# A change to a kernel

A Trainium2 kernel in Tile for eight cores. Each change is traced through the code before it is run; then its result is given, and at the end why.

## The inputs

From the reference program:

~~~python
D_MODEL = 1024
BATCH = 1
SEQ = 512
DEPTH = 2
GRID_W = 64
CTX_LEN = 256
EPS = 1e-6
N_MOD = 6
POOL_GROUPS = 4
POOL_GDIM = D_MODEL // 16
POOL_DIM = POOL_GROUPS * POOL_GDIM
POOL_WINDOWS = (2, 4, 8, 16)
SSD_HEADS = 4
SSD_HEAD_DIM = 64
SSD_INNER = SSD_HEADS * SSD_HEAD_DIM
SSD_GROUPS = 2
SSD_STATE = 64
SSD_CONV = 5
SSD_CHUNK = 128
SSD_DIRS = 2
SSD_XBC = SSD_INNER + 2 * SSD_GROUPS * SSD_STATE
SSD_PROJ = SSD_INNER + SSD_XBC + SSD_DIRS * SSD_HEADS
ATTN_HEADS = 4
ATTN_KV_HEADS = 2
HEAD_DIM = 128
ATTN_REP = ATTN_HEADS // ATTN_KV_HEADS
ATTN_DIM = ATTN_HEADS * HEAD_DIM
KV_DIM = ATTN_KV_HEADS * HEAD_DIM
ATTN_PROJ = ATTN_DIM + 2 * KV_DIM
Q_BLOCK = 128
ROPE_THETA = 10000.0
D_MIX = POOL_DIM + SSD_INNER + ATTN_DIM
D_IN = POOL_DIM + SSD_PROJ + ATTN_PROJ
D_FF = -(-(8 * D_MODEL) // (3 * 256)) * 256
kernel_name = 'hybrid_pool_ssd_gqa_dit_block'
_drawn_inputs = setup_float32
def setup_float32(seed: int = 0) -> dict:
    key = jax.random.key(0)
    ks = jax.random.split(key, 24)
    f32 = jnp.float32
    def nrm(k, shape, scale):
        return jax.random.normal(k, shape, f32) * scale
    dt0 = jnp.exp(jax.random.uniform(ks[13], (DEPTH, SSD_DIRS, SSD_HEADS), f32, math.log(1e-3), math.log(1e-1)))
    return {
        'x': nrm(ks[0], (BATCH, SEQ, D_MODEL), 1.0),
        'c': nrm(ks[1], (BATCH, D_MODEL), 1.0),
        'ctx': nrm(ks[2], (BATCH, CTX_LEN, D_MODEL), 1.0),
        'c_ctx': nrm(ks[3], (D_MODEL,), 1.0),
        'norm1_w': 1.0 + nrm(ks[4], (DEPTH, D_MODEL), 0.05),
        'norm2_w': 1.0 + nrm(ks[5], (DEPTH, D_MODEL), 0.05),
        'w_mod': nrm(ks[6], (DEPTH, D_MODEL, N_MOD * D_MODEL), 0.5 * D_MODEL ** -0.5),
        'b_mod': nrm(ks[7], (DEPTH, N_MOD * D_MODEL), 0.02),
        'w_in': nrm(ks[8], (DEPTH, D_MODEL, D_IN), D_MODEL ** -0.5),
        'pool_w': nrm(ks[9], (DEPTH, POOL_GROUPS, POOL_GDIM, POOL_GDIM), POOL_GDIM ** -0.5),
        'pool_scale': 1.0 + nrm(ks[10], (DEPTH, POOL_DIM), 0.1),
        'conv_w': nrm(ks[11], (DEPTH, SSD_CONV, SSD_XBC), SSD_CONV ** -0.5),
        'conv_b': nrm(ks[12], (DEPTH, SSD_XBC), 0.02),
        'dt_bias': dt0 + jnp.log(-jnp.expm1(-dt0)),
        'a_log': jnp.log(jax.random.uniform(ks[14], (DEPTH, SSD_DIRS, SSD_HEADS), f32, 1.0, 16.0)),
        'd_skip': 1.0 + nrm(ks[15], (DEPTH, SSD_DIRS, SSD_HEADS), 0.1),
        'ssd_norm_w': 1.0 + nrm(ks[16], (DEPTH, SSD_INNER), 0.05),
        'q_norm_w': 1.0 + nrm(ks[17], (DEPTH, HEAD_DIM), 0.05),
        'k_norm_w': 1.0 + nrm(ks[18], (DEPTH, HEAD_DIM), 0.05),
        'w_out': nrm(ks[19], (DEPTH, D_MIX, D_MODEL), D_MIX ** -0.5),
        'w1': nrm(ks[20], (DEPTH, D_MODEL, D_FF), D_MODEL ** -0.5),
        'w3': nrm(ks[21], (DEPTH, D_MODEL, D_FF), D_MODEL ** -0.5),
        'w2': nrm(ks[22], (DEPTH, D_FF, D_MODEL), D_FF ** -0.5),
    }
def setup_float32(seed=0):
    import zlib
    import numpy as np
    out = dict(_drawn_inputs(seed))
    spreads = {}
    factors = {'ctx': 4.852,
     'norm1_w': 3.055,
     'pool_scale': 2.761,
     'conv_b': 8.0,
     'd_skip': 8.0,
     'ssd_norm_w': 5.096,
     'q_norm_w': 8.0,
     'k_norm_w': 8.0}
    for name, (base, spread) in spreads.items():
        noise = np.random.default_rng([zlib.crc32(name.encode()), seed]).standard_normal(out[name].shape)
        drawn = base * np.exp(spread * noise) if base else spread * noise
        out[name] = jnp.asarray(drawn.astype(out[name].dtype))
    for name, factor in factors.items():
        out[name] = (out[name] * factor).astype(out[name].dtype)
    return out
def setup_inputs():
    return {k: jnp.asarray(v).astype(jnp.bfloat16) for k, v in setup_float32(0).items()}
~~~

## The kernel

This version passes the check below. Parts that the changes do not touch are left out, as marked.

~~~python
import numpy as np
import ml_dtypes
import concourse.bass as bass
from concourse import mybir
BF = mybir.dt.bfloat16
F32 = mybir.dt.float32
AF = mybir.ActivationFunctionType
OP = mybir.AluOpType
AX = mybir.AxisListType
GRP = [list(range(8))]
EPS = 1e-6
NEG = -1.0e30
TB_TRI, TB_SELC, TB_POOL = 0, 128, 256
TB_N = 256 + 480
# ... lines 15 to 34 left out
def _tables():
    tb = np.zeros((8, 128, TB_N), np.float32)
# ... lines 37 to 94 left out
def kernel(tc, ins, outs):
    nc = tc.nc
    pe, dve, act, gp, sp = nc.tensor, nc.vector, nc.scalar, nc.gpsimd, nc.sync
# ... lines 98 to 103 left out
    with contextlib.ExitStack() as es:
        cpool = es.enter_context(tc.sbuf_pool(name="const", bufs=1))
        wp = es.enter_context(tc.sbuf_pool(name="weights", bufs=1))
        ap_ = es.enter_context(tc.sbuf_pool(name="acts", bufs=1))
        tp = es.enter_context(tc.sbuf_pool(name="tmp", bufs=2))
        ps = es.enter_context(tc.psum_pool(name="psum", bufs=4))
        def psS(shape, dt=F32, tag="s", bufs=4):
            return ps.tile(shape, dt, name=tag, tag=tag, bufs=bufs)
        def psB(shape, dt=F32):
            return ps.tile(shape, dt, name="b", tag="b", bufs=2)
# ... lines 114 to 123 left out
        chain, depth, hold = [], [4], [None]
# ... lines 125 to 134 left out
        ident = cpool.tile([128, 128], BF, name="ident")
        ones = cpool.tile([128, 128], BF, name="ones")
# ... lines 137 to 159 left out
        def wpieces(l, nm):
            dct, c0, c1 = {"wxb": (wxb, 512, 1032), "wkv": (wkv, 1544, 2056), "wq": (wq, 1032, 1544), "wpz": (wpz, 0, 512)}[nm]
# ... lines 162 to 170 left out
        tb = cpool.tile([128, TB_N], BF, name="tb")
        hv = cpool.tile([128, 3, 16], BF, name="hv")
        cwl = []
        for (c0, n, off) in ((0, 64, bass.ds(hs_r * 64, 64)), (64, 64, bass.ds(g_r * 64 + 256, 64)), (128, 128, slice(384, 512))):
# ... lines 175 to 204 left out
        def load_wo(l, part=3):
            if l not in wo:
                wo[l] = wp.tile([128, 8, 1024], BF, name="wo", tag="wo")
            W = ins["w_out"][l]
            if part & 1:
                stream(out=wo[l][0:64, 0:4], in_=W[0:256].rearrange("(j r) n -> r j n", r=64))
                stream(out=wo[l][64:128, 0:4], in_=W[256:512].rearrange("(j r) n -> r j n", r=64))
            if part & 2:
                stream(out=wo[l][:, 4:6], in_=W[512:768].rearrange("(j r) n -> r j n", r=128))
                stream(out=wo[l][:, 6:8], in_=W[768:1024].rearrange("(j r) n -> r j n", r=128))
# ... lines 215 to 221 left out
        def load_w2(l):
            w2[l] = wp.tile([128, 3, 1024], BF, name="w2", tag="w2")
            stream(out=w2[l][:, 0:2], in_=ins["w2"][l, 0:256].rearrange("(j r) n -> r j n", r=128))
            stream(out=w2[l][0:96, 2], in_=ins["w2"][l, 256:352])
# ... lines 226 to 246 left out
        def mod_mm(l, t0, t1, nm):
            n = t1 - t0
            p = psS([128, n, 4])
            for t in range(t0, t1):
                pe.matmul(p[:, t - t0], wmod[l][:, t * 128:(t + 1) * 128], sc4[:].rearrange("p a b -> p (a b)"),
                          start=True, stop=True)
            snd0 = tp.tile([128, n, 2], F32, name="mods0")
            dve.tensor_copy(snd0[:], p[:, :, 0:2])
            snd = cpool.tile([128, n, 2], F32, name=f"mods{nm}")
            i = dve.tensor_tensor(snd[:], snd0[:], p[:, :, 2:4], OP.add)
            modp[l, t0] = snd
            return i
        def mod_ex(l, t0, t1):
            n = t1 - t0
            snd = modp[l, t0]
            rcv = cpool.tile([128, 8, n * 2], F32, name="modr", tag="modr")
            with tc.collective(replica_groups=GRP, shared_outs=[rcv[:]], sems=1) as cc:
                cc.remote_dma_broadcast_einops(rcv[:], snd[:].rearrange("p a b -> p (a b)"), remote_sem=cc.sems[0],
                                               repeat="R p f -> S p R f")
                cc.wait_inc(cc.sems[0], 16, acquire=[rcv[:]])
# ... lines 267 to 273 left out
        AS = {}
        def mod_as(l, which):
            sc = mod[l][:, (1 + 3 * which) * 8:(2 + 3 * which) * 8]
            A = cpool.tile([128, 8, 2], F32, name=f"A{l}{which}")
# ... lines 278 to 347 left out
        def fin_k(T1, H, h, kk, rs, S, dst):
            ks = slice(4 * kk, 4 * kk + 4)
            t1 = T1[:, ks, h * H:(h + 1) * H]
            dve.tensor_tensor(t1, t1, rs.unsqueeze(1).to_broadcast([128, 4, H]), OP.mult)
            for ci, a0, a1 in [(0, 0, 32)] + ([(1, 32, 48)] if H == 48 else []):
                dve.tensor_tensor(dst[:, ks, a0:a1], t1[:, :, a0:a1], S[:, ks, ci].unsqueeze(2).to_broadcast([128, 4, a1 - a0]), OP.add)
        def new_t1():
            return tp.tile([128, 8, 96], F32, name="t1", bufs=1)
        C6, S6, cw, cbias, hsel, scol, ncA, pscl = {}, {}, {}, {}, {}, {}, {}, {}
        def layer_consts(l):
            c2 = cpool.tile([96, 2, 128], F32, name="c2", tag="c2")
            s2 = cpool.tile([96, 2, 128], F32, name="s2", tag="s2")
            cos = tf[0:96, TF_COS:TF_COS + 128]
            sin = tf[0:96, TF_SIN:TF_SIN + 128].rearrange("p (a f t) -> p a f t", a=2, f=2)
            for j in range(2):
                w = qkw[:, j, l]
                gp.tensor_tensor(c2[:, j], cos, w, OP.mult)
                for hf in range(2):
                    w_ = w.rearrange("p (a f t) -> p a f t", a=2, f=2)[:, :, 1 - hf]
                    gp.tensor_tensor(s2[:, j].rearrange("p (a f t) -> p a f t", a=2, f=2)[:, :, hf], sin[:, :, hf], w_, OP.mult)
            C6[l], S6[l] = c2, s2
        def conv_consts(l):
            pcw = psS([128, 16], BF)
            pe.transpose(pcw[:, 0:6], cwst[0:6, l, 0:128], ident[0:6, 0:6])
            pe.transpose(pcw[:, 8:14], cwst[0:6, l, 128:256], ident[0:6, 0:6])
            cwc = cpool.tile([128, 16], F32, name=f"cwc{l}")
            cwb = cpool.tile([128, 2], BF, name=f"cwb{l}")
            cbs = cpool.tile([128, 2], F32, name=f"cbs{l}")
# ... lines 376 to 379 left out
            def pe_part():
                pcb = psS([128, 1])
                pe.matmul(pcb[:], tb[:, TB_SELC:TB_SELC + 128], cwb[:, 0:1], start=True, stop=True)
                return pcb
            def dve_part(pcb):
                cwm = cpool.tile([128, 2, 5, 128], BF, name="cwm", tag="cwm")
                for k in range(5):
                    (gp if l else dve).tensor_scalar(cwm[:, 0, k], ident[:], cwc[:, k:k + 1], None, OP.mult)
                for k in range(5):
                    (gp if l else dve).tensor_scalar(cwm[:, 1, k], tb[:, TB_SELC:TB_SELC + 128], cwc[:, 8 + k:9 + k], None, OP.mult)
                cw[l], cbias[l] = cwm, cbs
                hm = tp.tile([128, 3, 8], F32, name="hm")
                dve.tensor_tensor(hm[:], hv[:, :, l * 8:(l + 1) * 8],
                                  tf[:, TF_OHB:TF_OHB + 8].unsqueeze(1).to_broadcast([128, 3, 8]), OP.mult)
                h3 = cpool.tile([128, 3], F32, name=f"h3{l}")
                dve.tensor_reduce(h3[:], hm[:], axis=AX.X, op=OP.add)
                hsel[l] = h3
                dve.tensor_copy(cbs[:, 1:2], pcb[:])
            def act_part():
                ea = cpool.tile([128, 1], F32, name=f"ea{l}")
                act.activation(ea[:], hsel[l][:, 1:2], AF.Exp)
                ncA[l] = ea
            return pe_part, dve_part, act_part
        def fold_consts():
            p = psS([128, 80], BF)
            for l in range(2):
                pe.transpose(p[:, 4 * l:4 * l + 4], psc[0:4, l], ident[0:4, 0:4])
            pe.transpose(p[:, 16:80], vst[0:64, 1], ident[0:64, 0:64])
            sc_ = cpool.tile([128, 8], F32, name="scol")
            dve.tensor_copy(sc_[:], p[:, 0:8])
            psl = cpool.tile([64, 8], F32, name="psl")
            dve.tensor_copy(psl[:], p[0:64, 0:8])
            for l in range(2):
                scol[l] = sc_[:, 4 * l:4 * l + 4]
                pscl[l] = psl[:, 4 * l:4 * l + 4]
            vec_cols(1, p[:, 16:80])
        xpad = ap_.tile([128, 2, 776], BF, name="xpad")
        gp.memset(xpad[:], 0.0)
        P_all = ap_.tile([128, 3, 8, 96], BF, name="P_all")
        gp.memset(P_all[:, 2], 0.0)
        nones = cpool.tile([128, 128], BF, name="nones")
        p3 = cpool.tile([128, 6, 128], BF, name="p3")
        gp.memset(p3[:], 0.0)
        gp.memset(nones[:], -1.0)
        Pst = ap_.tile([128, 6, 64], F32, name="Pst")
        gp.memset(Pst[:], 0.0)
        ysrc = ap_.tile([64, 8, 96], BF, name="ysrc")
        gp.memset(ysrc[:], 0.0)
# ... lines 428 to 444 left out
        for l in range(2):
            last = l == 1
            A, S = AS[l, 0]
            if l == 0:
                for kk in range(2):
                    pre_k(xsT, 96, T1, None, kk, A)
                for kk in range(2):
                    ks = slice(4 * kk, 4 * kk + 4)
                    t1 = T1[:, ks]
                    dve.tensor_tensor(t1, t1, rs0[:].unsqueeze(1).to_broadcast([128, 4, 96]), OP.mult)
                    for ci, a0, a1 in ((0, 0, 32), (1, 32, 48)):
                        v = t1.rearrange("p k (h t) -> p k h t", h=2)[:, :, :, a0:a1]
                        dve.tensor_tensor(v, v, S[:, ks, ci].unsqueeze(2).unsqueeze(3).to_broadcast([128, 4, 2, a1 - a0]), OP.add)
                    act.copy(hi[:, ks], t1)
                    gp.tensor_tensor(lo[:, ks], t1, hi[:, ks], OP.subtract)
            dts = ap_.tile([96, 8], F32, name="dts")
            W = wxb[l]
            if l == 0:
                xBs = ap_.tile([128, 8, 96], BF, name="xBs")
                Cs = ap_.tile([128, 96], BF, name="Cs")
                pxx = psS([128, 2, 96])
                pbc = psS([128, 2, 96])
                pcd = psS([128, 104])
# ... lines 468 to 475 left out
            if l == 0:
                xd = xBs[:].rearrange("p (j m d) t -> p j m d t", j=2, m=2)
                for m in range(2):
                    dve.tensor_copy(xd[0:64, :, m], pxx[64 * m:64 * m + 64].unsqueeze(2).to_broadcast([64, 2, 2, 96]))
                    xe = act.copy(xBs[64:128, 4 * m:4 * m + 4], pbc[64 * m:64 * m + 64, 0].unsqueeze(1).to_broadcast([64, 4, 96]))
# ... lines 481 to 498 left out
            with tc.collective(replica_groups=GRP, shared_outs=[xBr[:], Cr[:], dtr[:]], sems=3) as cc:
                s0, s1, s2 = cc.sems
                cc.remote_dma_broadcast_einops(xBr[:], xBs[:], remote_sem=s0, rearrange="R p S f -> S p R f")
                cc.remote_dma_broadcast_einops(Cr[:], Cs[:], remote_sem=s1, repeat="R p f -> S p R f")
                cc.remote_dma_broadcast_einops(dtr[:], dts[:], remote_sem=s2, repeat="R p f -> S p R f")
                cc.wait_inc(s2, 16, acquire=[dtr[:]])
                cc.wait_inc(s0, 16, acquire=[xBr[:]])
                cc.wait_inc(s1, 16, acquire=[Cr[:]])
# ... lines 507 to 509 left out
            nh = len(hls)
            def proj(o, p, w, c0, c1, ks=range(8)):
                for k in ks:
                    pe.matmul(o, p[:, k], w[:, k, c0:c1], start=(k == 0 and p is hi), stop=(k == 7 and p is hls[-1]))
            sm = lambda nm, dt=F32, n=6: tp.tile([128, n], dt, name=nm, bufs=1)
            pq = psS([96, 512])
# ... lines 516 to 521 left out
            pk = psS([96, 256])
            for p in hls:
                proj(pk[:], p, wkv[l], 0, 256)
            for j, src in enumerate((xBr, Cr)):
                v = src[:].rearrange("p r (h t) -> p (r h) t", h=2)
                gp.tensor_copy(xpad[:, j, 2:514].rearrange("p (a t) -> p a t", t=32), v[:, :, 0:32])
                gp.tensor_copy(xpad[:, j, 518:774].rearrange("p (a t) -> p a t", t=16), v[:, :, 32:48])
# ... lines 529 to 536 left out
            def rope(eng, h0, n, src):
# ... lines 538 to 540 left out
                eng.tensor_tensor(r1[:], src, C6[l][:, j].unsqueeze(1).to_broadcast([96, n, 128]), OP.mult)
                s5 = S6[l][:, j].rearrange("p (a f t) -> p a f t", a=2, f=2)
                for hf in range(2):
                    eng.tensor_tensor(v5(r2[:])[:, :, :, hf], v5(src)[:, :, :, 1 - hf],
                                      s5[:, :, hf].unsqueeze(1).to_broadcast([96, n, 2, 32]), OP.mult)
                yield
                eng.tensor_tensor(r1[:], r1[:], r2[:], OP.add)
                yield
                rkb = rk[:, h0:h0 + n].unsqueeze(2).to_broadcast([96, n, 128])
                if HL[l]:
                    dve.tensor_tensor(r2[:], r1[:], rkb, OP.mult)
# ... lines 552 to 554 left out
                else:
                    dve.tensor_tensor(qkh[:, h0:h0 + n], r1[:], rkb, OP.mult)
                    yield
                yield
            hold[0] = act.copy(qcp[:], pq[:].rearrange("p (h c) -> p h c", c=128))
            if l == 1:
                load_w13(l, 0)
                load_w13(l, 1)
                load_w2(l)
            hold[0] = None
# ... lines 565 to 567 left out
            act.copy(kcp[:], pk[:].rearrange("p (h c) -> p h c", c=128))
# ... lines 569 to 573 left out
            rkk = rope(gp, 4, 2, kcp[:])
            next(rkk)
            next(rkk)
            pv_ = psS([96, 256])
# ... lines 578 to 580 left out
            act.copy(tms[:, :, 0:128].rearrange("p (v r) c -> p v r c", v=2),
                     pv_[:].rearrange("p (v c) -> p v c", v=2).unsqueeze(2).to_broadcast([96, 2, 4, 128]))
            dto = tp.tile([96, 8, 8], F32, name="dto", bufs=1)
            dtt = tp.tile([96, 8], F32, name="dtt", bufs=1)
            dve.tensor_tensor(dto[:], dtr[:], tf[0:96, TF_OHB:TF_OHB + 8].unsqueeze(1).to_broadcast([96, 8, 8]), OP.mult)
            dve.tensor_reduce(dtt[:], dto[:], axis=AX.X, op=OP.add)
            pdt = psS([128, 6])
# ... lines 588 to 595 left out
            vdt, ab, ex, ln, dt_, a_ = sm("vdt"), sm("abd"), sm("exd"), sm("lnd"), sm("dtd"), sm("ad")
            dve.tensor_scalar(vdt[:], pdt[:], hsel[l][:, 0:1], None, OP.add)
            dve.scalar_tensor_tensor(ab[:], vdt[:], -1.0, vdt[:], OP.mult, OP.max)
            act.activation(ex[:], ab[:], AF.Exp, scale=-1.0)
            act.activation(ln[:], ex[:], AF.Ln, bias=1.0)
            next(rq)
            dve.scalar_tensor_tensor(dt_[:], vdt[:], 0.0, ln[:], OP.max, OP.add)
            dve.tensor_scalar(a_[:], dt_[:], ncA[l][:, 0:1], -1.0, OP.mult, OP.mult)
            next(rkk)
            next(rkk)
            def conv(j, pc, part):
                c0, o, n = ((0, 0, 512), (512, 516, 256))[part]
                for k in range(5):
                    pe.matmul(pc[:, c0:c0 + n], cw[l][:, j, k], xpad[:, j, o + k:o + k + n], start=(k == 0), stop=(k == 4))
            pcX = psB([128, 1024])
            conv(0, pcX, 0)
            conv(0, pcX, 1)
            atq = ap_.tile([128, 8, 48 * nh], BF, name="atq", tag="u1")
            atk = [ap_.tile([128, 8, 96], BF, name=f"atk{j}") for j in range(nh)]
            def tr_q(j):
                pTq = psS([128, 4, 96], BF)
                for h in range(4):
                    pe.transpose(pTq[:, h], (qkh, qkl)[j][:, h], ident[0:96, 0:96])
                return lambda cp: cp(atq[:, :, 48 * j:48 * j + 48], pTq[:].rearrange("p h (f t) -> p (h f) t", f=2))
            def tr_k(j):
                pTk = psS([128, 2, 96], BF)
                for h in range(2):
                    pe.transpose(pTk[:, h], (qkh, qkl)[j][:, 4 + h], ident[0:96, 0:96])
                dve.tensor_copy(
                    atk[j][:].rearrange("p (v r) t -> p v r t", v=2), pTk[:].unsqueeze(2).to_broadcast([128, 2, 4, 96]))
            pcs = psS([128, 2, 6])
            pe.matmul(pcs[:, 0], tf[:, TF_TRI:TF_TRI + 128], a_[:], start=True, stop=True)
            pe.matmul(pcs[:, 1], onesf[:], a_[:], start=True, stop=True)
            tq = [tr_q(j) for j in range(nh)]
            tq[0](act.copy)
            csl, res, dd, Dd, et = sm("csl"), sm("res"), sm("dd"), sm("Dd"), sm("et")
            c18 = tp.tile([128, 6, 3], BF, name="c18", bufs=1)
            dve.tensor_copy(csl[:], pcs[:, 0])
            dve.tensor_tensor(dd[:], pcs[:, 1], csl[:], OP.subtract)
            if nh == 2:
                tq[1](dve.tensor_copy)
            act.activation(Dd[:], dd[:], AF.Exp)
            act.activation(et[:], pcs[:, 1], AF.Exp)
            table("silu_and_others")
            for j in range(nh):
                tr_k(j)
            dve.tensor_copy(c18[:, :, 0], csl[:])
            dve.tensor_tensor(res[:], csl[:], c18[:, :, 0], OP.subtract)
            dve.tensor_copy(c18[:, :, 1], res[:])
            dve.tensor_tensor(c18[:, :, 2], res[:], c18[:, :, 1], OP.subtract)
            pcC = psB([128, 1024])
            conv(1, pcC, 0)
            conv(1, pcC, 1)
            XB = ap_.tile([128, 768], BF, name="XB")
            Cc = ap_.tile([128, 768], BF, name="Cc")
            zs = ap_.tile([96, 256], F32, name="zs")
            act.activation(XB[:], pcX[:, 0:768], AF.Silu, bias=cbias[l][:, 0:1])
            ca = act.activation(Cc[:], pcC[:, 0:768], AF.Silu, bias=cbias[l][:, 1:2])
            p3p = psS([3, 6, 128], BF)
# ... lines 655 to 662 stand in the diff
            tmr = ap_.tile([96, 8, 160], BF, name="tmr", tag="hr10")
            with tc.collective(replica_groups=GRP, shared_outs=[aqr[:]] + [a[:] for a in akr], sems=1 + nh) as cc:
                jobs = [(aqr, atq), (akr[0], atk[0])] + ([(akr[1], atk[1])] if nh == 2 else [])
                for sem, (o, i_) in zip(cc.sems, jobs):
                    cc.remote_dma_broadcast_einops(o[:], i_[:], remote_sem=sem, rearrange="R p S f -> S p R f")
# ... lines 668 to 677 stand in the diff
                load_w13(l, 1)
                load_wo(0, 1)
            hold[0] = None
            pX = psS([128, 6, 128], BF)
            for i in range(6):
                pe.transpose(pX[:, i], XB[:, i * 128:(i + 1) * 128], ident[:])
            Xp = tp.tile([128, 6, 64], BF, name="Xp", bufs=1)
            Xd = tp.tile([128, 6, 64], BF, name="Xd", bufs=1)
            Bt = tp.tile([128, 6, 64], BF, name="Bt", bufs=1)
            dve.tensor_copy(Bt[:], pX[:, :, 64:128])
# ... lines 688 to 714 stand in the diff
                    pv = pA[:].rearrange("p (a t) -> p a t", t=16)
                    Pd = P_all[:, 2].rearrange("p r (h t) -> p (r h) t", h=2)[:, :, 32:48]
                for c, o in chunks:
                    pe.matmul(o, qv(0), kv(0, c), start=True, stop=(nh == 1))
                    if nh == 2:
                        pe.matmul(o, qv(0), kv(1, c), start=False, stop=False)
                        pe.matmul(o, qv(1), kv(0, c), start=False, stop=True)
                sco[qt] = (pv, Pd)
            mxs, rss, dgs = {}, {}, {}
            def smax(qt):
                mx = tp.tile([128, 1], F32, name=f"mx{qt}", bufs=1)
                dve.tensor_reduce(mx[:], sco[qt][0], axis=AX.XY, op=OP.max)
                nm = tp.tile([128, 1], F32, name=f"nm{qt}", bufs=1)
                i = dve.tensor_scalar(nm[:], mx[:], -sc, None, OP.mult)
                mxs[qt] = nm
                return i
            def sexp(qt):
                pv, Pd = sco[qt]
                rss[qt] = tp.tile([128, 1], F32, name=f"rs{qt}", bufs=1)
                act.activation(Pd, pv, AF.Exp, scale=sc, bias=mxs[qt][:, 0:1], accum_out=rss[qt][:])
            def sdiag(qt):
                rr = tp.tile([128, 1], F32, name=f"rr{qt}", bufs=1)
                dve.reciprocal(rr[:], rss[qt][:])
                dg = tp.tile([128, 128], BF, name=f"dg{qt}", bufs=1)
                dve.tensor_scalar(dg[:], ident[:], rr[:, 0:1], None, OP.mult)
                dgs[qt] = dg
            def transp(qt, engs):
                for q4 in range(2):
                    pTt = psS([96, 4, 128])
                    for r in range(4):
                        pe.matmul(pTt[:, r], P_all[:, qt, 4 * q4 + r], dgs[qt][:], start=True, stop=True)
# ... lines 746 to 770 stand in the diff
                                         Pst[64:128, bass.ds(b0, 1)].rearrange("p o c -> p (o c)"),
                                         et[64:128, bass.ds(b0, 1)],
                                         pst[64:128, bass.ds(b0, 1)].rearrange("p o c -> p (o c)"), OP.mult, OP.add)
            scores(1)
            ppz = psS([96, 512])
            for k in range(8):
                pe.matmul(ppz[:], hi[:, k], wpz[l][:, k, 0:512], start=(k == 0), stop=(k == 7))
            qg = act.copy(tms[:, :, 128:160], ppz[:, 0:256].rearrange("p (s c) -> p s c", s=8))
# ... lines 779 to 789 stand in the diff
            Pb = tp.tile([128, 6, 64], BF, name="Pb", bufs=1)
            dve.tensor_copy(Pb[64:128], Pst[64:128])
            M = tp.tile([128, 768], BF, name="M", tag="sq")
            dve.tensor_tensor(M[:, 0:512], pSs[0][:], E[:, 0:512], OP.mult)
            dve.tensor_tensor(M[:, 512:768], pSs[1][:], E[:, 512:768], OP.mult)
            smax(1)
            sexp(1)
            sdiag(0)
            pys = [psS([64, 512]), psS([64, 256])]
            for i in range(4 if last else 6):
                o = pys[i // 4][:, (i % 4) * 128:(i % 4 + 1) * 128]
                pe.matmul(o, Pb[64:128, i], Cd[64:128, i * 128:(i + 1) * 128], start=True, stop=False)
                pe.matmul(o, Xp[:, i], M[:, i * 128:(i + 1) * 128], start=False, stop=True)
            aos = ap_.tile([128, 8, 48], BF, name="aos")
            def pv(qt):
                qs = slice(qt * 128, (qt + 1) * 128)
                pO = psB([128, 128])
                for r in range(8):
                    pe.matmul(pO[:], tmr[:, r, 0:128], PT[:, r, qs], start=(r == 0), stop=(r == 7))
# ... lines 809 to 817 stand in the diff
            pe.matmul(pP[:], pm(0), u, start=True, stop=False)
            pe.matmul(pP[:, 1:8], pm(1), u[:, 0:7], start=False, stop=False)
            pe.matmul(pP[:, 0:7], pm(2), u[:, 1:8], start=False, stop=False)
# ... lines 821 to 847 stand in the diff
                s1, s2 = cc.sems[0:2]
                cc.remote_dma_broadcast_einops(ysr[:], ysrc[:], remote_sem=s1, rearrange="R p S f -> S p R f")
                cc.remote_dma_broadcast_einops(plr[:], pls[:], remote_sem=s2, rearrange="R p S f -> S p R f")
                if l == 0:
                    cc.remote_dma_broadcast_einops(mb[:], modp[0, 16][:].rearrange("p a b -> p (a b)"), remote_sem=cc.sems[2],
                                                   repeat="R p f -> S p R f")
                    modp[0, 16] = mb
                cc.wait_inc(s1, 16, acquire=[ysr[:]])
# ... lines 856 to 862 stand in the diff
            pg = psS([96, 4, 64])
            for h in range(4):
                for d in range(2):
                    pe.matmul(pg[:, h], ysr[:, 2 * h + d], ident[0:64, 0:64], start=(d == 0), stop=(d == 1))
            pp_ = psS([64, 4, 96], BF)
            for j in range(4):
                pe.transpose(pp_[:, j], plr[:, 2 * j:2 * j + 2].rearrange("p a c -> p (a c)"), ident[0:96, 0:96])
            warm_b(2)
            gt = tp.tile([96, 256], F32, name="gt", tag="r1")
            dve.tensor_tensor(gt[:], pg[:].rearrange("p h c -> p (h c)"), zs[:], OP.mult)
            gq = tp.tile([96, 256], F32, name="gq", tag="r1")
            gs = tp.tile([96, 2], F32, name="gs", bufs=1)
            for g in range(2):
                act.activation(gq[:, 128 * g:128 * g + 128], gt[:, 128 * g:128 * g + 128], AF.Square,
                               accum_out=gs[:, g:g + 1])
            gr = tp.tile([96, 2], F32, name="gr", bufs=1)
            rstd(gr[:], gs[:], 1.0 / 128.0, "grl")
            pooled = ap_.tile([64, 4, 96], BF, name="pooled")
            act.copy(pooled[:], pp_[:])
            if not last:
                sdiag(2)
                pv(1)
            stg = ap_.tile([96, 4, 64], BF, name="stg")
            dve.tensor_tensor(stg[:].rearrange("p (g h) c -> p g h c", g=2),
                              gt[:].rearrange("p (g h c) -> p g h c", g=2, h=2),
                              gr[:].unsqueeze(2).unsqueeze(3).to_broadcast([96, 2, 2, 64]), OP.mult)
            if not last:
                transp(2, "ad")
            ppw = psS([64, 4, 96])
            for j in range(4):
                pe.matmul(ppw[:, j], pwst[:, l, j], pooled[:, j], start=True, stop=True)
            pmx = psS([128, 4, 96], BF)
            for j in range(4):
                pe.transpose(pmx[64:128, j], stg[:, j], ident[0:96, 0:96])
            mx8 = ap_.tile([128, 4, 96], BF, name="mx8")
            for p0, src, scl in ((0, ppw[:], pscl[l]), (64, pmx[64:128], scol[l][64:128])):
                if last:
                    dve.tensor_tensor(mx8[p0:p0 + 64, :, 0:64].rearrange("p j (h t) -> p j h t", h=2),
                                      src.rearrange("p j (h t) -> p j h t", h=2)[:, :, :, 0:32],
                                      scl.unsqueeze(2).unsqueeze(3).to_broadcast([64, 4, 2, 32]), OP.mult)
                else:
                    dve.tensor_tensor(mx8[p0:p0 + 64], src, scl.unsqueeze(2).to_broadcast([64, 4, 96]), OP.mult)
            av = pv(nq - 1)
            if l == 0:
                hold[0] = av
                load_wmod(1, 0, 6144)
                hold[0] = None
            aor = ap_.tile([128, 8, 48], BF, name="aor")
            with tc.collective(replica_groups=GRP, shared_outs=[aor[:]], sems=1) as cc:
                cc.remote_dma_broadcast_einops(aor[:, :, 0:nt], aos[:, :, 0:nt], remote_sem=cc.sems[0],
                                               rearrange="R p S f -> S p R f")
                cc.wait_inc(cc.sems[0], 16, acquire=[aor[:]])
# ... lines 915 to 917 left out
            pmo = [psS([128, 2, T]) for _ in range(4)]
            pof = lambda d: pmo[d // 2][:, d % 2]
            g1 = mod[l][:, 16:24]
            if last:
# ... lines 922 to 932 left out
            for d in range(8):
# ... lines 934 to 936 left out
                if d % 2:
# ... lines 938 to 940 left out
                    for ci, a0, a1 in ((0, 0, 32), (1, 32, 48))[0:1 if last else 2]:
                        dve.tensor_tensor(v(tg[:, :, 0:T], a0, a1), v(pmo[q][:], a0, a1),
                                          g1[:, 2 * q:2 * q + 2, ci].unsqueeze(2).unsqueeze(3).to_broadcast([128, 2, 2, a1 - a0]), OP.mult)
                    xo_ = xsT[:, 2 * q:2 * q + 2]
                    def radd(eng, q=q, tg=tg, xo_=xo_):
                        if last:
                            eng.tensor_tensor(v(cur[:, 2 * q:2 * q + 2], 0, 32), v(tg[:, :, 0:T], 0, 32), v(xo_, 0, 32), OP.add)
                        else:
                            eng.tensor_tensor(xo_, xo_, tg[:], OP.add)
                    if q < 2:
                        radd(gp)
# ... lines 952 to 968 left out
            with tc.collective(replica_groups=GRP, shared_outs=[t[:] for hh in hrs for t in hh], sems=4) as cc:
                for i in range(4):
                    cc.remote_dma_broadcast_einops(hrs[i // 2][i % 2][:], h2[:, i // 2, 4 * (i % 2):4 * (i % 2) + 4, 0:nt],
                                                   remote_sem=cc.sems[i], repeat="R p k f -> S p R k f")
                for i in range(4):
                    cc.wait_inc(cc.sems[i], 16, acquire=[hrs[i // 2][i % 2][:]])
            warm(4)
            if l == 0:
                mod_mm(1, 0, 48, "1")
# ... lines 978 to 980 left out
            def ffn_up(half, hook=None):
# ... lines 982 to 985 left out
                def mm(f, wi, ks):
                    if ks[0] == 0:
                        pp13[f, wi] = psS([128, 384])
# ... lines 989 to 991 left out
                def glu(f):
                    fn = fns[f]
                    p1, p3 = pp13[f, 0], pp13[f, 1]
                    sg = tp.tile([128, 384], BF, name="sg", bufs=2)
                    si = act.activation(sg[0:fn, 0:NP], p1[0:fn, 0:NP], AF.Silu)
                    if l == 0 and half == 0 and f == 0:
                        hold[0] = si
                        for nm in ("wxb", "wkv", "wq", "wpz"):
                            load_win(1, nm)
                        hold[0] = None
                        load_wo(1)
                    dve.tensor_tensor(G[0:fn, f, 0:NP], p3[0:fn, 0:NP], sg[0:fn, 0:NP], OP.mult)
# ... lines 1004 to 1020 left out
            def ffn_down(half, G, hook=None):
                ys = ap_.tile([128, 2, 8, 4, nt], BF, name="ys", tag=f"u{half}")
                for d in range(8):
                    pY = psS([128, 384])
# ... lines 1025 to 1030 left out
                    if last:
                        if d % 2:
                            act.activation(dst, src, AF.Copy, scale=g2[:, d, 0:1])
                        else:
                            dve.tensor_scalar(dst, src, g2[:, d, 0:1], None, OP.mult)
                    else:
                        (act.copy if d % 2 else dve.tensor_copy)(dst, src)
# ... lines 1038 to 1043 left out
            def rs_send(cc, sems, half, ys):
                for c in range(2):
                    cc.remote_dma_broadcast_einops(yrs[half][c][:], ys[:, c].rearrange("p r d t -> p r (d t)"),
                                                   remote_sem=sems[c], rearrange="R p S f -> S p R f")
            def rs_wait(cc, sems, half):
                for c in range(2):
                    cc.wait_inc(sems[c], 16, acquire=[yrs[half][c][:]])
            def ffn_rs(half, ys):
                with tc.collective(replica_groups=GRP, shared_outs=new_yr(half), sems=2) as cc:
                    rs_send(cc, cc.sems, half, ys)
                    rs_wait(cc, cc.sems, half)
            def ffn_add(half, c, src, xo):
                d0 = 4 * c
                cs_ = cur[:, d0:d0 + 4, H * half:H * half + H]
                if last:
                    dve.tensor_tensor(xo[:, d0:d0 + 4], src, cs_, OP.add)
                    return
                tg = tp.tile([128, 4, 48], F32, name="tg2", tag="tg", bufs=4)
                for ci, a0, a1 in ((0, 0, 32), (1, 32, 48)):
                    dve.tensor_tensor(tg[:, :, a0:a1], src[:, :, a0:a1],
                                      g2[:, d0:d0 + 4, ci].unsqueeze(2).to_broadcast([128, 4, a1 - a0]), OP.mult)
                dve.tensor_tensor(cs_, tg[:, :, 0:nt], cs_, OP.add)
            def ffn_red(half, c, xo):
                red = tp.tile([128, 4, nt], F32, name="red", tag="tg", bufs=4)
                dve.tensor_reduce(red[:].rearrange("p d t -> p (d t)"), yrs[half][c][:].rearrange("p r f -> p f r"),
                                  axis=AX.X, op=OP.add)
                ffn_add(half, c, red[:], xo)
            def ffn_sum(half, c, xo):
                pR = psS([128, 4, nt])
                for r in range(8):
                    pe.matmul(pR[:].rearrange("p d t -> p (d t)"), ident[:], yrs[half][c][:, r], start=(r == 0), stop=(r == 7))
                ffn_add(half, c, pR[:], xo)
            def new_xo():
                return tp.tile([128, 8, 32], BF, name="xo") if last else None
            def out_tr(xo, ot, c):
                po = psB([32, 4, 128], BF)
                for k in range(4):
                    pe.transpose(po[:, k], xo[:, 4 * c + k], ident[:])
                (act.copy if c else dve.tensor_copy)(ot[:], po[:].rearrange("p k c -> p (k c)"))
# ... lines 1083 to 1086 left out
            def out_send(cc, c, sem, orr, ot):
                cc.remote_dma_broadcast_einops(orr[c][:], ot[c][:], remote_sem=sem, repeat="R p f -> S p R f")
# ... lines 1089 to 1091 left out
            c1 = {}
            def up0(f):
                if f == 0:
                    layer_consts(1)
                    c1["pe"], c1["dve"], c1["act"] = conv_consts(1)
                elif f == 1:
                    c1["dve"](c1["pe"]())
# ... lines 1099 to 1101 left out
            G0 = ffn_up(0, None if last else up0)
# ... lines 1103 to 1105 left out
            if not last:
# ... lines 1107 to 1113 left out
                c1["act"]()
                hi = ap_.tile([128, 8, 96], BF, name="hi")
                A, S = AS[1, 0]
                xBs = ap_.tile([128, 8, 96], BF, name="xBs")
                Cs = ap_.tile([128, 96], BF, name="Cs")
                def evac1(h):
                    xd = xBs[:].rearrange("p (j m d) t -> p j m d t", j=2, m=2)
                    hs_ = slice(48 * h, 48 * h + 48)
                    for m in range(2):
                        dve.tensor_copy(xd[0:64, :, m, :, hs_], pxx[64 * m:64 * m + 64, :, hs_].unsqueeze(2).to_broadcast([64, 2, 2, 48]))
                        act.copy(xBs[64:128, 4 * m:4 * m + 4, hs_], pbc[64 * m:64 * m + 64, 0, hs_].unsqueeze(1).to_broadcast([64, 4, 48]))
                st1 = {}
                def dn1(d):
# ... lines 1127 to 1131 left out
                    elif d in (4, 6):
                        fin_k(T1, 48, 0, d // 2 - 2, st1["rs"][:, 0:48], S, hv48(hi, 0))
                ys1 = ffn_down(1, G1, dn1)
                ffn_rs(1, ys1)
                pxx, pbc, pcd = psS([128, 2, 96]), psS([128, 2, 96]), psS([128, 104])
# ... lines 1137 to 1143 left out
                pwm = psB([128, 512])
                for _ in range(5):
                    pe.matmul(pwm[:], ident[:], wrm[:], start=True, stop=True)
                sq = tp.tile([128, 8, 96], BF, name="sq")
                pss = psS([128, 96])
                for c in range(2):
                    cs4 = slice(4 * c, 4 * c + 4)
                    pR = psB([128, 4, nt])
                    for r in range(8):
                        pe.matmul(pR[:].rearrange("p d t -> p (d t)"), ident[:], yrs[1][c][:, r], start=(r == 0), stop=(r == 7))
# ... lines 1154 to 1156 left out
                pwm = psB([128, 512])
                for k in range(8):
                    if k == 0:
                        for _ in range(2):
                            pe.matmul(pwm[:], ident[:], wrm[:], start=True, stop=True)
                    pe.matmul(pss[:, 0:48], onesd[:], sq[:, k, 0:48], start=(k == 0), stop=(k == 7))
                    if k in (3, 7):
                        for _ in range(2 if k == 3 else 5):
                            pe.matmul(pwm[:], ident[:], wrm[:], start=True, stop=True)
# ... lines 1166 to 1179 left out
            else:
# ... lines 1181 to 1186 left out
                with tc.collective(replica_groups=GRP, shared_outs=new_yr(1) + [orr[0][:], orr[1][:]], sems=4) as cc:
                    rs_send(cc, cc.sems, 1, ys1)
                    for c in range(2):
                        out_send(cc, c, cc.sems[2 + c], orr, ot0)
                    rs_wait(cc, cc.sems, 1)
                    for c in range(2):
                        cc.wait_inc(cc.sems[2 + c], 16, acquire=[orr[c][:]])
# ... lines 1194 to 1203 left out
                with tc.collective(replica_groups=GRP, shared_outs=[orr[0][:], orr[1][:]], sems=2) as cc:
                    for c in range(2):
                        out_send(cc, c, cc.sems[c], orr, ot1)
                    for c in range(2):
                        cc.wait_inc(cc.sems[c], 16, acquire=[orr[c][:]])
                for c in range(2):
                    out_dma(1, c, orr)
~~~

## The check

Each version is built for the chip and then run in the instruction-level simulator with its race detector on. The run must end, and the outputs must be finite and agree with the reference within bounds. A version can fail by a data race, a semaphore race, a deadlock, NaN or inf, wrong values, a read of memory that it has not written, or a refusal by the build. The simulator fills memory that was never written with NaN and refuses most reads of bytes that still belong to an earlier tile. Tile gives a tile its slot at its first write; tiles of one tag take their slots in the order in which the code first writes them, while other ready work may be reordered; a deadlock over slots is found when the kernel is built.

## Change 1, to the kernel above

~~~diff
--- before.py
+++ after.py
@@ -655,8 +655,6 @@
             for j in range(6):
                 pe.transpose(p3p[:, j], c18[:, j], ident[:])
             dve.tensor_copy(p3[0:3], p3p[:])
-            if l == 0:
-                fold_consts()
             table("natural_log_exp_and_others")
             aqr = ap_.tile([128, 8, 48 * nh], BF, name="aqr", tag="hr00")
             akr = [ap_.tile([128, 8, 96], BF, name=f"akr{j}") for j in range(nh)]
@@ -668,10 +666,6 @@
                 for sem, (o, i_) in zip(cc.sems, jobs):
                     cc.wait_inc(sem, 16, acquire=[o[:]])
             PT = ap_.tile([96, 8, 384], BF, name="PT", tag="u0")
-            qc = ap_.tile([128, 2, 384], BF, name="qc")
-            for j in range(nh):
-                dve.tensor_copy(qc[:, j, 0:256].rearrange("p (r t) -> p r t", t=32), aqr[:, :, 48 * j:48 * j + 32])
-                dve.tensor_copy(qc[:, j, 256:384].rearrange("p (r t) -> p r t", t=16), aqr[:, :, 48 * j + 32:48 * j + 48])
             hold[0] = ca
             if l == 0:
                 load_w13(l, 0, 2)
@@ -688,27 +682,19 @@
             dve.tensor_tensor(Xp[:], pX[:, :, 0:64], dt_[:].unsqueeze(2).to_broadcast([128, 6, 64]), OP.mult)
             dve.tensor_tensor(Xd[:], Xp[:], Dd[:].unsqueeze(2).to_broadcast([128, 6, 64]), OP.mult)
             p3f = p3[:].rearrange("k j t -> k (j t)")
-            pL = psB([128, 1024])
-            for c0, c1 in ((0, 4), (4, 6)):
-                o = pL[:, c0 * 128:c1 * 128]
-                pe.matmul(o, ones[:], p3f[:, c0 * 128:c1 * 128], start=True, stop=False)
-                pe.matmul(o, ident[:], tb[:, TB_TRI:TB_TRI + 128].unsqueeze(1).to_broadcast([128, c1 - c0, 128]),
-                          start=False, stop=False)
-                for j in range(c0, c1):
-                    pe.matmul(pL[:, j * 128:(j + 1) * 128], p3[:, j], nones[:], start=False, stop=(j == c1 - 1))
             sc = 128.0 ** -0.5
             nq = 2 if last else 3
             sco = {}
             def scores(qt):
                 if qt < 2:
-                    qv = lambda j: qc[:, j, qt * 128:(qt + 1) * 128]
+                    qv = lambda j: aqr[:, 4 * qt:4 * qt + 4, 48 * j:48 * j + 32]
                     kv = lambda j, c: akr[j][:, 4 * c:4 * c + 4]
                     pA = psB([128, 2, 512])
                     chunks = [(c, pA[:, c, 0:384]) for c in range(2)]
                     pv = pA[:, :, 0:384]
                     Pd = P_all[:, qt].rearrange("p (c r) t -> p c (r t)", c=2)
                 else:
-                    qv = lambda j: qc[:, j, 256:384]
+                    qv = lambda j: aqr[:, :, 48 * j + 32:48 * j + 48]
                     kv = lambda j, c: akr[j][:].rearrange("p r (h t) -> p r h t", h=2)[:, :, :, 32:48]
                     pA = psS([128, 256])
                     chunks = [(0, pA[:])]
@@ -746,25 +732,33 @@
                     cp = act.copy if engs[q4] == "a" else dve.tensor_copy
                     cp(PT[:, 4 * q4:4 * q4 + 4, qt * 128:(qt + 1) * 128], pTt[:])
             scores(0)
+            pst = psS([128, 6, 64])
+            for i in range(6):
+                pe.matmul(pst[64:128, i], Bt[:, i], Xd[:, i], start=True, stop=True)
             pFs = [psS([128, 512]), psS([128, 256])]
             for c0, c1 in ((0, 512), (512, 768)):
                 pe.matmul(pFs[c0 // 512][64:128], ones[:, 0:64], p3f[:, c0:c1], start=True, stop=True)
-            pst = psS([128, 6, 64])
-            for i in range(6):
-                pe.matmul(pst[64:128, i], Bt[:, i], Xd[:, i], start=True, stop=True)
+            pL = psB([128, 1024])
+            for c0, c1 in ((0, 4), (4, 6)):
+                o = pL[:, c0 * 128:c1 * 128]
+                pe.matmul(o, ones[:], p3f[:, c0 * 128:c1 * 128], start=True, stop=False)
+                pe.matmul(o, ident[:], tb[:, TB_TRI:TB_TRI + 128].unsqueeze(1).to_broadcast([128, c1 - c0, 128]),
+                          start=False, stop=False)
+                for j in range(c0, c1):
+                    pe.matmul(pL[:, j * 128:(j + 1) * 128], p3[:, j], nones[:], start=False, stop=(j == c1 - 1))
             pSs = [psS([128, 512]), psS([128, 256])]
             for i in range(6):
                 pe.matmul(pSs[i // 4][:, (i % 4) * 128:(i % 4 + 1) * 128], XB[64:128, i * 128:(i + 1) * 128],
                           Cc[64:128, i * 128:(i + 1) * 128], start=True, stop=True)
             E = tp.tile([128, 768], BF, name="E", tag="G", bufs=2)
             F = tp.tile([128, 768], BF, name="F", tag="G", bufs=2)
-            act.activation(E[:], pL[:, 0:768], AF.Exp)
             for c0, c1 in ((0, 512), (512, 768)):
                 act.activation(F[64:128, c0:c1], pFs[c0 // 512][64:128], AF.Exp)
             Cd = tp.tile([128, 768], BF, name="Cd", tag="sq")
             gp.tensor_tensor(Cd[64:128], Cc[64:128], F[64:128], OP.mult)
             smax(0)
             sexp(0)
+            act.activation(E[:], pL[:, 0:768], AF.Exp)
             for k in range(5):
                 b0, b1 = blk(k), blk(k + 1)
                 dve.scalar_tensor_tensor(Pst[64:128, bass.ds(b1, 1)].rearrange("p o c -> p (o c)"),
@@ -779,11 +773,6 @@
             zc = tp.tile([96, 256], F32, name="zc", bufs=1)
             ze = tp.tile([96, 256], F32, name="ze", bufs=1)
             act.copy(zc[:], ppz[:, 256:512])
-            hold[0] = qg
-            if l == 0:
-                load_wo(0, 2)
-                load_w2(0)
-            hold[0] = None
             with tc.collective(replica_groups=GRP, shared_outs=[tmr[:]], sems=1) as cc:
                 cc.remote_dma_broadcast_einops(tmr[:], tms[:], remote_sem=cc.sems[0], rearrange="R p S f -> S p R f")
                 cc.wait_inc(cc.sems[0], 16, acquire=[tmr[:]])
@@ -809,9 +798,14 @@
                 n = 32 if qt < 2 else 16
                 dst = aos[:, 4 * qt:4 * qt + 4, 0:32] if qt < 2 else aos[:, :, 32:48]
                 return (dve.tensor_copy if qt == nq - 1 else act.copy)(dst, pO[:].rearrange("p (r t) -> p r t", t=n))
-            transp(0, "ad" if last else "aa")
+            transp(0, "aa")
+            yv = ysrc[:].rearrange("p r (h t) -> p (r h) t", h=2)
+            dve.scalar_tensor_tensor(yv[:, :, 0:32], XB[0:64, 0:512].rearrange("p (a t) -> p a t", t=32),
+                                     hsel[l][0:64, 2:3], pys[0][:].rearrange("p (a t) -> p a t", t=32), OP.mult, OP.add)
             if not last:
-                scores(2)
+                dve.scalar_tensor_tensor(yv[:, :, 32:48], XB[0:64, 512:768].rearrange("p (a t) -> p a t", t=16),
+                                         hsel[l][0:64, 2:3], pys[1][:].rearrange("p (a t) -> p a t", t=16),
+                                         OP.mult, OP.add)
             pm = lambda m: tb[0:96, TB_POOL + 96 * m:TB_POOL + 96 * (m + 1)]
             pP = psS([96, 8, 32])
             u = tmr[:, :, 128:160]
@@ -821,27 +815,27 @@
             pe.matmul(pP[:, 0:1], pm(3), u[:, 0:1], start=False, stop=False)
             pe.matmul(pP[:, 7:8], pm(4), u[:, 7:8], start=False, stop=True)
             pls = ap_.tile([96, 8, 32], BF, name="pls")
-            act.copy(pls[:], pP[:])
+            hold[0] = act.copy(pls[:], pP[:])
             if l == 0:
-                mod_mm(0, 16, 48, "0b")
-                mb = cpool.tile([128, 8, 64], F32, name="modr", tag="modr")
-            yv = ysrc[:].rearrange("p r (h t) -> p (r h) t", h=2)
-            dve.scalar_tensor_tensor(yv[:, :, 0:32], XB[0:64, 0:512].rearrange("p (a t) -> p a t", t=32),
-                                     hsel[l][0:64, 2:3], pys[0][:].rearrange("p (a t) -> p a t", t=32), OP.mult, OP.add)
+                load_wo(0, 2)
+                load_w2(0)
+            hold[0] = None
             if not last:
-                dve.scalar_tensor_tensor(yv[:, :, 32:48], XB[0:64, 512:768].rearrange("p (a t) -> p a t", t=16),
-                                         hsel[l][0:64, 2:3], pys[1][:].rearrange("p (a t) -> p a t", t=16),
-                                         OP.mult, OP.add)
+                scores(2)
             dve.scalar_tensor_tensor(ze[:], zc[:], -1.0, zc[:], OP.mult, OP.max)
+            act.activation(ze[:], ze[:], AF.Exp, scale=-1.0)
+            act.activation(ze[:], ze[:], AF.Ln, bias=1.0)
             ysr = ap_.tile([64, 8, 96], BF, name="ysr")
             plr = ap_.tile([96, 8, 32], BF, name="plr")
             if not last:
                 smax(2)
                 sexp(2)
             sdiag(1)
-            act.activation(ze[:], ze[:], AF.Exp, scale=-1.0)
-            act.activation(ze[:], ze[:], AF.Ln, bias=1.0)
             pv(0)
+            if l == 0:
+                mod_mm(0, 16, 48, "0b")
+                fold_consts()
+                mb = cpool.tile([128, 8, 64], F32, name="modr", tag="modr")
             dve.scalar_tensor_tensor(ze[:], zc[:], 0.0, ze[:], OP.min, OP.subtract)
             act.activation(ze[:], ze[:], AF.Exp)
             with tc.collective(replica_groups=GRP, shared_outs=[ysr[:], plr[:]] + ([mb[:]] if l == 0 else []), sems=3 - l) as cc:
@@ -856,7 +850,7 @@
                 cc.wait_inc(s2, 16, acquire=[plr[:]])
                 if l == 0:
                     cc.wait_inc(cc.sems[2], 16, acquire=[mb[:]])
-            gp.tensor_tensor(zs[:], zc[:], ze[:], OP.mult)
+            dve.tensor_tensor(zs[:], zc[:], ze[:], OP.mult)
             nt = 32 if last else 48
             T = 64 if last else 96
             transp(1, "ad")
~~~

### Trace

Step 1. Inventory, in diff order.
- Hunk 1: `fold_consts()` leaves its place after `p3`; one psS tile `p` moves with it.
- Hunk 2: tile `qc` and its copies from `aqr` go.
- Hunk 3: `pL` (psB, two banks) leaves this place; `qv` reads `aqr[:, 4*qt:4*qt+4, 48*j:48*j+32]` or `aqr[:, :, 48*j+32:48*j+48]`.
- Hunk 4: `pst` comes before `pFs`; `pL` is built after `scores(0)`; `E` is written after `sexp(0)`. Tags: s, b, G.
- Hunk 5: the `load_wo(0, 2)`/`load_w2(0)` block leaves `qg`.
- Hunk 6: `transp(0, "aa")` always; the `ysrc` writes come before `pP`; `scores(2)` moves.
- Hunk 7: the loads hang on the `pls` copy; `scores(2)` follows them; the `ze` Exp/Ln moves up; `mod_mm`, `fold_consts` and `mb` come after `pv(0)`.
- Hunk 8: `zs` moves from gp to dve.

Step 2. Hunk 1: does anything read `scol`, `pscl` or the `vec_cols(1, ...)` output between the old and new places? Lines 655 to 862 are all printed or in the diff. None of them names these. The first printed reader is the `mx8` loop with `pscl[l]` and `scol[l][64:128]`, after the ysr collective. The body of `vec_cols` is left out, but its call still precedes everything after that collective. Order is preserved.

Step 3. Hunks 2 and 3: do the values agree? Old `qc` column for qt<2 was r*32+t over r=0..7, sliced at qt*128. For qt=0 that is r 0..3 and for qt=1 r 4..7, exactly `4*qt:4*qt+4`, inner t 0..31. For qt=2 the column is r*16+t, r 0..7, from offset 32: `aqr[:, :, 48*j+32:48*j+48]`. With nh=2, j=1 starts at 48 and ends at 96, the width of `aqr`. With nh=1 only j=0 is used. In the last layer nq=2, so qt=2 does not occur. Column order is identical.

Step 4. Is the new operand legal? The stationary is bf16 in SBUF, 128 partitions in dim 0, then steps (48*nh, 1) with counts (4, 32) or (8, 16): 128 columns. The SBUF page of the Trainium skill says an operand takes partitions from dim 0, and later dims are element steps along the partition; both patterns stay inside the row of 8*48*nh elements. Start offsets are even bytes. A two-free-dim moving operand against a flat output is already accepted in `kv`. The printed code has no two-free-dim stationary, and whether the builder compares shapes there is not shown. The skill gives fast weight load a column-step range; 48*nh is at most 96, well within it. No printed rule refuses the operand; this remains the least familiar access.

Step 5. Who writes `aqr` before PE reads it? The broadcast writes it and `cc.wait_inc(sem, 16, acquire=[o[:]])` covers `aqr` as the first of `jobs`, as it covers `akr`, which PE reads directly too. Does the longer life of `aqr` clash with its tag `hr00`? The last read is `scores(2)`, before the ysr collective. The printed next candidates, `hrs`, come in the FFN, after. The slot can be released.

Step 6. Hunk 4, tag b, two slots. First writes: `pcX` slot 0, `pcC` slot 1, `pA(0)` slot 0, `pL` slot 1, `pA(1)` slot 0, `pO` slot 1. `pA(0)` needs the XB Silu done; `pL` needs the Cc Silu done. `pA(1)` needs `smax(0)` on DVE and `sexp(0)` on ACT. On ACT, ahead of `sexp(0)` stand only the F exps, whose `pFs` matmuls are earlier on PE. On DVE, `smax(0)` follows Bt, Xp, Xd, all fed by `pX` and earlier results. `pO` needs E read from `pL`; E follows `sexp(0)`. There is no cycle.

Step 7. Tag s, four slots, layer 0, if taken in rotation, starting with `pX`=a: `pst`=b, `pFs0`=c, `pFs1`=d, `pSs0`=a, `pSs1`=b, `ppz`=c, `pys0`=d, `pys1`=a.
- `pSs0` waits for Xp's read of `pX`.
- `pSs1`, if it takes `pst`'s slot, waits for the scan on `pst`: DVE runs `smax(0)` first, and `scores(0)` precedes on PE.
- `ppz` and `pys0` wait for the F exps.
- `pys1` waits for the first M product, which needs E and so `pL`, earlier on PE.

Continuing: `pTt`=b (second M), `pTt`=c (`qg` and `zc` copies on ACT), `pP`=d, `pA(2)`=a, `mod_mm`=b, `fold`=c, then `transp(1)`=d, a.

Step 8. Would `pP`=d or `pA(2)`=a block for ever? Their predecessors `pys0` and `pys1` are read by the two `yv` operations, now written before `pP`. On DVE these follow M, `smax(1)` and `sdiag(0)`; the last needs `rss[0]` from `sexp(0)`. PE has issued `scores(1)` and `pys` by then. `mod_mm` and `fold` wait on the two `PT` copies on ACT, which follow `sexp(1)`. `transp(1)` waits for the `pls` copy and `sexp(2)`, ahead of it on ACT. All waits point backwards in every queue. In the last layer `pys1` gets no write, hence no slot, and `pA(2)`, `mod_mm` and `fold` are absent; the sequence only shortens.

Step 9. Tag G: F is now first written before E. They take two of two slots in the order F, E; F is read by `Cd`, E by M, each after its own write. F is written on 64:128 and read only there. The `pL` text is unchanged: `start=True` first on each half, each half in its own bank (columns 0–511, 512–767), so no second clear in one bank while open. `p3` is read by `pL` before the next layer's `p3` copy.

Step 10. Hunks 5 to 7, loads: `hold[0] = act.copy(pls[:], pP[:])` depends on the tmr collective. Could that collective await these loads? `wo` and `w2` are used after it, in the output projection and `ffn_down`. The body of `stream` is left out, so its queue is unseen; the code order among stream calls is unchanged up to `load_wmod(1, ...)`. No printed waiter sits before the hold.

Step 11. `ze`: DVE writes |zc|, ACT Exp then Ln in place, DVE min/subtract, ACT Exp, then `zs`. The order survives the move, and Exp and Ln precede the next table change in print. `mod_mm(0, 16, 48, "0b")` still sets `modp[0, 16]` before the broadcast into `mb`; `mb` is still created before its collective. `ysrc` in layer 1 overwrites the bytes sent in layer 0, after that send's tracked access.

Step 12. Hunk 8: `zs` on dve reads two SBUF inputs, `zc` and `ze`, both from partition 0, so they share a start quadrant and the Vector page's hang clause does not apply. Its inputs come from ACT work ahead of any wait on DVE: `pv(0)`'s copy and `sexp(2)` need only `smax(2)`, earlier on DVE.

Step 13. Weighing: values, slots, acquisitions and in-order queues all close. The riskiest new access is the strided stationary `aqr[:, 4 * qt:4 * qt + 4, 48 * j:48 * j + 32]`; its bytes are closed by `cc.wait_inc(sem, 16, acquire=[o[:]])`, leaving a small chance of a builder refusal over its shape. The forecast is that the version should pass.

Verdict before the run: it passes the check (chance of passing: 86 in 100).

### Result

The version was refused by the build.

~~~text
AssertionError: matmul: the stationary operand (lhsT) lowers to [[768, 128], [96, 4], [1, 32]], which must be a [K, M] pattern with exactly one free dimension (got 3 dims including the partition dim); slice or rearrange lhsT so its free dims merge (the compiler back end: "RHS AP can only have one free dimension")
~~~

## Trying a fix

Step 4 came close but trusted that nothing refuses the pattern. The message gives `[[768, 128], [96, 4], [1, 32]]` as the stationary operand: row 8*96 = 768, so `nh` is 2, then four senders 96 elements apart with 32 tokens each. A sender's run ends at 32 while the next starts at 96, so the two free dims cannot merge; one free dim is required. The line set off by the change is `qv = lambda j: aqr[:, 4 * qt:4 * qt + 4, 48 * j:48 * j + 32]`. The `qt` 2 form has the same slip with [96, 8], [1, 16], and `nh` 1 would still leave steps 48 and 1. The `kv` patterns are moving operands, not named here. A repair can pack 128 query columns contiguously. The received layout is sender-major, so no slice does this; local copies into `qc` after the acquire do, for both forms.

~~~diff
--- before.py
+++ after.py
@@ -667,4 +667,8 @@
                     cc.wait_inc(sem, 16, acquire=[o[:]])
             PT = ap_.tile([96, 8, 384], BF, name="PT", tag="u0")
+            qc = ap_.tile([128, 2, 384], BF, name="qc")
+            for j in range(nh):
+                dve.tensor_copy(qc[:, j, 0:256].rearrange("p (r t) -> p r t", t=32), aqr[:, :, 48 * j:48 * j + 32])
+                dve.tensor_copy(qc[:, j, 256:384].rearrange("p (r t) -> p r t", t=16), aqr[:, :, 48 * j + 32:48 * j + 48])
             hold[0] = ca
             if l == 0:
@@ -688,5 +692,5 @@
             def scores(qt):
                 if qt < 2:
-                    qv = lambda j: aqr[:, 4 * qt:4 * qt + 4, 48 * j:48 * j + 32]
+                    qv = lambda j: qc[:, j, qt * 128:(qt + 1) * 128]
                     kv = lambda j, c: akr[j][:, 4 * c:4 * c + 4]
                     pA = psB([128, 2, 512])
@@ -695,5 +699,5 @@
                     Pd = P_all[:, qt].rearrange("p (c r) t -> p c (r t)", c=2)
                 else:
-                    qv = lambda j: aqr[:, :, 48 * j + 32:48 * j + 48]
+                    qv = lambda j: qc[:, j, 256:384]
                     kv = lambda j, c: akr[j][:].rearrange("p r (h t) -> p r h t", h=2)[:, :, :, 32:48]
                     pA = psS([128, 256])
~~~

Every `qv` slice of `qc` is 128 adjacent elements, so it lowers to one free dim of step 1. The copies stand on DVE before `Bt` and before `scores(0)`, where the passing version had them, and `qc` takes only the space it had there. The moved `pL`, `E`, `scores(2)`, `mod_mm` and `fold_consts` stay moved; their slot order on tags s, b and G closes in a recount. The left-out `stream` body and a fault hidden by the refusal remain the risk. Chance of passing: 87 in 100.

The patched version passed the check.

The run confirms that packed `qc` slices are accepted and that the remaining reordering passes; the patched version was not run on a chip. The patch cures the refused operand by changing the operand itself. It gives up the direct read of `aqr`: the DVE copies return, and `scores` waits for them again. The rest of the change stays, though no run tested any one part of it alone.

## Why change 1 failed

The deciding rule comes from the build's own message: a stationary operand is a [K, M] pattern whose columns follow one single step. Before the change the two `tensor_copy` operations per `j` supplied that, because they packed each sender's tokens one after another in `qc` before `pe.matmul` took its slice. The acquire on `aqr` orders the bytes but cannot change their layout.

On a chip. The build refuses this version, so no program exists and nothing reaches a chip.

The trace in hindsight. Step 4 went wrong. It wrote down the very pattern, "steps (48*nh, 1) with counts (4, 32) or (8, 16)", then closed it with "No printed rule refuses the operand". That closes a step on the absence of a rule. It leaned on the SBUF page's partition rule, which does not decide how many free dims a stationary operand may have, and on `kv`, which is the moving operand.

The printed code gave the warning. The first kernel copied `aqr` into `qc` with two `tensor_copy` operations per `j`, and `qc[:, j, 256:384]` is one packed run even though `kv` for the same `qt` is left strided: work spent on the stationary side alone. Other printed stationaries with known layout, such as `p3[:, j]` and `ones[:, 0:64]`, have one free dim.

Step 13 did name this access as the riskiest and a builder refusal over its shape as the remaining chance, yet weighed it as small. The runs showed no second fault behind it: the patched version passed with the rest of the change in place. The slot and queue recounts of steps 6 to 9 fit that result. Step 12 said too much with "need only `smax(2)`": the copy in `pv(0)` also needs `dgs[0]`, which `sdiag(0)` makes on DVE and `transp(0, "aa")` reads to fill `PT`. That work too is earlier on DVE than `zs`, so the slip changes nothing in its conclusion.

To carry over. When a change removes a packing copy and feeds a strided slice to a matmul as the stationary operand, work out whether its free dims merge into one; by the message, more than one is refused, even where the moving operand may keep several.
